# A change to a kernel

A Trainium2 kernel in raw Bass. Each change is traced through the code before it is run; then its result is given, and at the end why.

## The inputs

From the reference program:

~~~python
D_MODEL = 1024
BATCH = 1
SEQ = 1024
DEPTH = 1
DEC_BATCH = 8
DEC_SEQ = 4
PAST_LEN = 8192
PAGE_SIZE = 128
N_META = 16
CONV_CH = D_MODEL // 2
SCONV_K = 3
GDN_HEADS = 4
GDN_DK = 128
GDN_DV = 128
GDN_CONV_K = 4
CHUNK = 64
FFN_HIDDEN = 4 * D_MODEL
EPS = 1e-6
QKV_W = GDN_HEADS * (2 * GDN_DK + GDN_DV)
O_B = 0
O_C = O_B + CONV_CH
O_H = O_C + CONV_CH
O_QKV = O_H + CONV_CH
O_G = O_QKV + QKV_W
O_A = O_G + GDN_HEADS * GDN_DV
O_BETA = O_A + GDN_HEADS
IN_W = O_BETA + GDN_HEADS
MIX_W = CONV_CH + GDN_HEADS * GDN_DV
kernel_name = 'hymba_shortconv_gated_deltanet_step'
_drawn_inputs = setup_inputs
def setup_inputs(seed: int = 0) -> dict:
    key = jax.random.key(seed)
    ks = jax.random.split(key, 20)
    nrm = jax.random.normal
    f32 = jnp.float32
    x_prompt = nrm(ks[0], (BATCH, SEQ, D_MODEL), f32)
    x_sample = nrm(ks[1], (DEC_BATCH, DEC_SEQ, D_MODEL), f32)
    state_conv_a = nrm(ks[2], (DEPTH, DEC_BATCH, SCONV_K - 1, CONV_CH), f32)
    state_conv_qkv = nrm(ks[3], (DEPTH, DEC_BATCH, GDN_CONV_K - 1, QKV_W), f32)
    state_ssm = 0.3 * nrm(ks[4], (DEPTH, DEC_BATCH, GDN_HEADS, GDN_DK, GDN_DV), f32)
    meta_tokens = nrm(ks[5], (N_META, D_MODEL), f32)
    norm_mix = 1.0 + 0.02 * nrm(ks[6], (DEPTH, D_MODEL), f32)
    w_in = nrm(ks[7], (DEPTH, D_MODEL, IN_W), f32) * D_MODEL ** -0.5
    conv_a_w = nrm(ks[8], (DEPTH, SCONV_K, CONV_CH), f32) * SCONV_K ** -0.5
    conv_qkv_w = nrm(ks[9], (DEPTH, GDN_CONV_K, QKV_W), f32) * GDN_CONV_K ** -0.5
    a_log = jnp.log(jax.random.uniform(ks[10], (DEPTH, GDN_HEADS), f32, 1.0, 16.0))
    dt = jnp.exp(jax.random.uniform(ks[11], (DEPTH, GDN_HEADS), f32, np.log(1e-3), np.log(1e-1)))
    dt_bias = dt + jnp.log(-jnp.expm1(-dt))
    gdn_norm = 1.0 + 0.02 * nrm(ks[12], (DEPTH, GDN_DV), f32)
    w_out = nrm(ks[13], (DEPTH, MIX_W, D_MODEL), f32) * MIX_W ** -0.5
    norm_ffn = 1.0 + 0.02 * nrm(ks[14], (DEPTH, D_MODEL), f32)
    w_up = nrm(ks[15], (DEPTH, D_MODEL, FFN_HIDDEN), f32) * D_MODEL ** -0.5
    w_down = nrm(ks[16], (DEPTH, FFN_HIDDEN, D_MODEL), f32) * FFN_HIDDEN ** -0.5
    norm_final = 1.0 + 0.02 * nrm(ks[17], (D_MODEL,), f32)
    return {'x_prompt': x_prompt, 'x_sample': x_sample, 'state_conv_a': state_conv_a,
            'state_conv_qkv': state_conv_qkv, 'state_ssm': state_ssm, 'meta_tokens': meta_tokens,
            'norm_mix': norm_mix, 'w_in': w_in, 'conv_a_w': conv_a_w, 'conv_qkv_w': conv_qkv_w,
            'a_log': a_log, 'dt_bias': dt_bias, 'gdn_norm': gdn_norm, 'w_out': w_out,
            'norm_ffn': norm_ffn, 'w_up': w_up, 'w_down': w_down, 'norm_final': norm_final}
def setup_inputs(seed=0):
    import zlib
    import numpy as np
    out = dict(_drawn_inputs(seed))
    spreads = {}
    factors = {'gdn_norm': 8.0, 'norm_ffn': 3.591, 'norm_final': 2.87}
    for name, (base, spread) in spreads.items():
        noise = np.random.default_rng([zlib.crc32(name.encode()), seed]).standard_normal(out[name].shape)
        drawn = base * np.exp(spread * noise) if base else spread * noise
        out[name] = __import__('jax').numpy.asarray(drawn.astype(out[name].dtype))
    for name, factor in factors.items():
        out[name] = (out[name] * factor).astype(out[name].dtype)
    return out
~~~

## The kernel

This version passes the check below. Parts that the changes do not touch are left out, as marked.

~~~python
from contextlib import ExitStack
import numpy as np
import concourse.bass as bass
from concourse import mybir
ALU = mybir.AluOpType
ACT = mybir.ActivationFunctionType
AX = mybir.AxisListType
F32 = mybir.dt.float32
F32R = mybir.dt.float32r
P = 128
D = 1024
KT = D // P
SEQ, META, NSEQ, LSEQ = 1024, 16, 8, 4
NH = 4
# ... lines 15 to 20 left out
NT = 1 + SEQ // P
# ... lines 22 to 31 left out
SOLVED, SOLVED_SMALL = 32, 16
# ... lines 33 to 75 left out
def build(nc, x_prompt, x_sample, state_conv_a, state_conv_qkv, state_ssm, meta_tokens, norm_mix, w_in,
# ... lines 77 to 80 left out
    with ctx:
# ... lines 82 to 93 left out
        def place(name, shape, dt, offset):
            return nc.alloc_sbuf_tensor_at(name, shape, dt, offset=offset)
        def small(name, shape):
# ... lines 97 to 101 left out
            assert at["small"] <= 229368, name
            return t
        def sem(name):
            return ctx.enter_context(nc.semaphore(name))
        ps_pair = [ctx.enter_context(nc.psum_tensor(f"banks{i}", [P, 2, 512], F32)) for i in range(4)]
        ps = [ps_pair[i // 2][:, i % 2, :] for i in range(8)]
        xh = place("xn_high", [P, KT, TOK], F32R, R1)
        xl = place("xn_low", [P, KT, TOK], F32R, R1 + KT * SLOT)
        kf = place("k_feat", [P, NH, TOK], F32, RK)
        vf = place("v_feat", [P, NH, TOK], F32, RK + 16 * SLOT)
        qf = place("q_feat", [P, NH, TOK], F32, RQ)
        ya_h = place("ya_high", [P, NH, TOK], F32R, RYA)
        ya_l = place("ya_low", [P, NH, TOK], F32R, RYA + 4 * SLOT)
        yb_h = place("yb_high", [P, NH, TOK], F32R, RK + 4 * SLOT)
        yb_l = place("yb_low", [P, NH, TOK], F32R, RK)
        hT = place("hT", [P, KT, TOK], F32, RK + 16 * SLOT)
        hg_h = place("hg_high", [P, KT, TOK], F32R, R1)
        hg_l = place("hg_low", [P, KT, TOK], F32R, R1 + KT * SLOT)
        OPB = 2 * (FB // 2) * HALF * 4
        op_h = {x: place(f"op_high_{x}", [P, FB // 2, HALF], F32R, RK + OPB * i) for i, x in enumerate(OPS)}
        op_l = {x: place(f"op_low_{x}", [P, FB // 2, HALF], F32R, RK + OPB * i + OPB // 2) for i, x in enumerate(OPS)}
        w_raw = [place(f"w_raw{i}", [P, KT, P], F32, RING + 4096 * i) for i in range(2)]
        w_h = [place(f"w_high{i}", [P, KT, P], F32R, RING + 4096 * (2 + i)) for i in range(2)]
        w_l = [place(f"w_low{i}", [P, KT, P], F32R, RING + 4096 * (4 + i)) for i in range(2)]
        w_pair = [place(f"w_pair{i}", [P, FB, 2 * P], F32, RING + 4096 * i) for i in range(2)]
        z = [place(f"conv_row{i}", [P, ZB // 4], F32, RZ + ZB * i) for i in range(2)]
        x_big = place("x_tok", [P, NT - 1, D], F32, RYA)
        x_small = place("x_tok0", [P, D], F32, RZ)
        square_out = place("square_out", [P, D], F32, RK)
        rows_q = place("rows_q", [28, QKVW], F32, RG)
        rows_a = place("rows_a", [19, CONV], F32, RG + 6144)
        rows_n = place("rows_n", [16, P], F32, RG + 8192)
        ab_raw = place("ab_raw", [P, KT, 8], F32, RG + 3 * SLOT)
        ab_w = place("ab_w", [P, KT, 16], F32R, RG + 3 * SLOT + 256)
        abT = place("abT", [16, TOK], F32, RK + 4 * SLOT)
        sq = [place(f"squares{i}", [P, TOK], F32, RYA + i * SLOT) for i in range(2)]
        sq_h = [place(f"squares_high{i}", [P, TOK], F32R, RYA + (2 + i) * SLOT) for i in range(2)]
        sq_l = [place(f"squares_low{i}", [P, TOK], F32R, RYA + (4 + i) * SLOT) for i in range(2)]
        NROW = 3 * NH
        pick = place("pick", [P, 2 * NROW], F32R, RYA + 6 * SLOT)
        ssr = place("ss_rows", [NROW, 3 * P], F32, RYA + 7 * SLOT)
        cm = small("c_main", [P, 2 * P + 2 * C0 + 2 * NH])
        eye, upper = cm[:, 0:P], cm[:, P:2 * P]
        upper_s, same_s = cm[0:C0, 2 * P:2 * P + C0], cm[0:C0, 2 * P + C0:2 * P + 2 * C0]
        fold_ab = cm[0:16, 2 * P + 2 * C0:]
        one = small("one", [P, 1])
        mhalf = small("minus_half", [P, 1])
        tq = small("tq", [P, QKVW // P, 28])
        ta = small("ta", [P, CONV // P, 19])
        tn = small("tn", [P, 16])
        gn = small("gdn_norm_col", [P, 1])
        al = small("a_log_b", [P, NH])
        dtb = small("dt_bias_b", [P, NH])
        last_in = [small(f"last_in{i}", [P, 27]) for i in range(2)]
        last_out = [small(f"last_out{i}", [27, P]) for i in range(2)]
        ssx = small("ssx", [P, NT])
        rx = small("rx", [P, NT])
        ab = small("ab", [P, NT, 2 * NH])
        sc = {n: small(n, [P, NT, NH]) for n in
              ("g", "beta", "gneg", "eg", "egl", "eglb", "nk", "rk", "c", "p", "kd_s", "rq_s", "sso", "fo", "tmp")}
        g_seq = small("g_seq", [P, NSEQ, NH])
        eg_seq = small("eg_seq", [P, NSEQ, NH])
# ... lines 164 to 174 stand in the diff
        assert FREE + 7 * HB + 1024 <= R1
        lev = {k: cg[:, P // 2 * i:P // 2 * (i + 1)] for i, k in enumerate(LEVELS)}
# ... lines 177 to 183 stand in the diff
        inverse0 = place("inverse0", [NB0, SB0], F32, FREE + 6 * HB + 4 * SB0)
        outer0 = place("outer0", [NB0, SB0 // 4], F32, FREE + 2 * HB)
        Dm = [place(f"decay{i}", [P, NH * P], F32, RG + i * HB) for i in range(2)]
        At_s = [place(f"At_spilled{i}", [P, NH * P], F32, RG + (2 + i) * HB) for i in range(2)]
        gate = [place(f"gate_row{i}", [P, TOK], F32, RG + i * SLOT) for i in range(2)]
        vn = place("vn", [P, NH * P], F32, RG + 2 * SLOT)
        wn = place("wn", [P, NH * P], F32, RG + 2 * SLOT + HB)
        pb = {k: place(f"pairs{k}", [P, NH * P], F32, RG + 2 * SLOT + (2 + i) * HB) for i, k in enumerate(LEVELS)}
        ahead_small = place("ahead_small", [P, C0], F32, RG + 2 * SLOT + 4 * HB)
        assert 4 * HB + 4 * C0 <= 2 * SLOT
        qk0 = place("qk0", [C0, NH * C0], F32, RG + 2 * SLOT + HB)
        RV = RK + 16 * SLOT
        vnew = place("v_new", [P, NH * P], F32, RV)
        ob = place("o_tok", [P, NH * P], F32, RV + HB)
        t1 = place("qs_scaled", [P, NH * P], F32, RV + 2 * HB)
        ybt = place("yb_full", [P, NH, P], F32, RV + 3 * HB)
        S = place("S", [P, NH * P], F32, RV + 4 * HB)
        vt = place("v_tile", [P, NH, P], F32, RV + 5 * HB)
        gt = [place(f"gate_tile{i}", [P, NH, P], F32, RV + (6 + i) * HB) for i in range(2)]
        assert 8 * HB <= 4 * SLOT
        SSs = [place(f"S_sample{i}", [P, 2, NSEQ, P], F32, RYA + (2 + 4 * i) * SLOT) for i in range(2)]
        vm = [place(f"v_masked{i}", [C0, NSEQ, P], F32, RYA + (1 + 4 * i) * SLOT) for i in range(2)]
        wsT = place("ws_feat", [P, NH, C0], F32, RYA)
        qsT = place("qs_feat", [P, NH, C0], F32, RYA + HC)
        wq = place("wq_sample", [P, NH, NSEQ, 2 * LSEQ], F32, RYA + 2 * HC)
        Y0 = place("Y_t0", [C0, NH * C0], F32, RYA + 2 * HC + 1024)
        assert 3 * HC + 1024 <= SLOT
        kd0 = place("kd_t0", [C0, NH * P], F32, RYA + 4 * SLOT)
        v_meta = place("v_meta", [C0, NH * P], F32, RYA + 4 * SLOT + HB)
        def scratch(name, shape):
            return nc.dram_tensor(name, shape, F32, kind="Internal").ap()
        BP = SOLVED * P + SOLVED
        BP0 = SOLVED_SMALL * C0 + SOLVED_SMALL
        At_d, X_d, Y_d = [scratch(n, [(NT - 1) * NH * P // SOLVED, BP]) for n in ("At_kept", "X_kept", "Y_kept")]
        At0_d, Y0_d = [scratch(n, [NB0, BP0]) for n in ("At0_kept", "Y0_kept")]
        D_d = scratch("decay_kept", [NT - 1, P, NH * P])
# ... lines 220 to 226 stand in the diff
            [RK + NP * OPB, RK + NP * OPB + ROW, FREE, FREE + ROW, FREE + 2 * ROW, RZ])]
        assert NP * OPB + 2 * ROW <= 16 * SLOT and ROW <= NT * P * 4
        s_tmp = [place(f"w_sum{i}", [P, FB // 2, P], F32, FREE + 3 * ROW + 1024 * i) for i in range(2)]
        assert FREE + 3 * ROW + 2048 <= R1
        u_h = place("u_last_high", [P, FB, KEPT], F32R, R1)
        u_l = place("u_last_low", [P, FB, KEPT], F32R, R1 + FB * ROW)
        wx_h = [place(f"w_last_high{i}", [P, FB, 2 * P], F32R, R1 + 2 * FB * ROW + 8192 * i) for i in range(PAIRS)]
        wx_l = [place(f"w_last_low{i}", [P, FB, 2 * P], F32R, R1 + 2 * FB * ROW + 8192 * i + 4096) for i in range(PAIRS)]
        assert 2 * FB * ROW + 8192 * PAIRS <= 16 * SLOT
        nfin = place("norm_final_b", [P, D], F32, RK)
        yt = [place(f"y_tok{i}", [P, D], F32, RK + 4096 * (1 + i)) for i in range(NY)]
        assert 4096 * (1 + NY) <= NP * OPB
        LAST_GROUPS = (1, 2, 0)
        FIN = [t for g in LAST_GROUPS for t in GTILES[g]]
        def fin_bank(r):
            return 0 if r == NT - 1 else 4 + 2 * (r % 2)
        O_BANK, S_BANK, L_BANK, M_BANK = 4, 5, 6, 7
        s_norm = sem("s_norm"); s_row = sem("s_row"); s_xin = [sem(f"s_xin{i}") for i in range(5)]; s_const = sem("s_const")
        x_sq = sem("x_sq"); x_pow = sem("x_pow"); x_ms = sem("x_ms"); x_scaled = sem("x_scaled")
        x_turned = sem("x_turned"); x_high = sem("x_high"); x_low = sem("x_low")
        set_ones = sem("set_ones"); rows_turned = sem("rows_turned"); rows_kept = sem("rows_kept")
        ab_hi = sem("ab_hi"); ab_lo = sem("ab_lo"); ab_made = sem("ab_made"); ab_kept = sem("ab_kept")
        ab_turned = sem("ab_turned"); ab_tok = sem("ab_tok"); ab_act = sem("ab_act"); g_ready = sem("g_ready")
        g_summed = sem("g_summed"); g_kept = sem("g_kept"); g_exp = sem("g_exp")
        w_load = [sem("w_load0"), sem("w_load1")]
        w_high = sem("w_high"); w_low = sem("w_low"); acc_done = sem("acc_done")
        acc_read_act = sem("acc_read_act"); acc_read_dve = sem("acc_read_dve")
        z_hist = sem("z_hist"); conv_done = sem("conv_done"); silu_done = sem("silu_done")
        last_cols = sem("last_cols"); last_turned = sem("last_turned"); last_kept = sem("last_kept")
        last_sent = [sem("last_sent0"), sem("last_sent1")]
        ya_high_s = sem("ya_high_s")
        ya_low_s = sem("ya_low_s")
        sq_full = sem("sq_full"); sq_high = sem("sq_high"); sq_low = sem("sq_low"); pick_set = sem("pick_set")
        ss_rows = sem("ss_rows"); ss_turned = sem("ss_turned"); ss_done = sem("ss_done")
        norms_mid = sem("norms_mid"); norms_root = sem("norms_root"); norms_done = sem("norms_done")
        s_levels = sem("s_levels"); s_ahead = sem("s_ahead"); s_states = sem("s_states")
        g_rows = sem("g_rows"); g_diff = sem("g_diff"); d_exp = sem("d_exp"); kk_made = sem("kk_made"); kk_kept = sem("kk_kept")
        d_sent = [sem("d_sent0"), sem("d_sent1")]; at_sent = [sem("at_sent0"), sem("at_sent1")]
        gathered = sem("gathered"); gathered0 = sem("gathered0"); inverse_set = sem("inverse_set")
        solved = sem("solved"); solved_turned = sem("solved_turned"); solved0 = sem("solved0")
        pb_zero = sem("pb_zero"); zeroed = sem("zeroed")
        x_sent = sem("x_sent"); y_sent = sem("y_sent"); y0_sent = sem("y0_sent"); y0_load = sem("y0_load")
        v_sent = sem("v_sent"); gate_sent = [sem("gate_sent0"), sem("gate_sent1")]
        at_load = sem("at_load"); x_load = sem("x_load"); y_load = [sem("y_load0"), sem("y_load1")]
        d_load = sem("d_load"); v_load = sem("v_load"); gate_load = [sem("gate_load0"), sem("gate_load1")]
        p_made = sem("p_made"); p_kept = sem("p_kept"); xy_made = sem("xy_made"); xy_kept = sem("xy_kept")
        k_turned = sem("k_turned"); k_kept = sem("k_kept"); qk_made = sem("qk_made"); qk_kept = sem("qk_kept")
        v_turned = sem("v_turned"); vn_kept = sem("vn_kept"); w_made = sem("w_made"); w_kept = sem("w_kept")
        v_made = sem("v_made"); qs_made = sem("qs_made"); v_kept = sem("v_kept"); qs_kept = sem("qs_kept")
        os_made = sem("os_made"); s_kept = sem("s_kept"); o_kept = sem("o_kept"); o_sq = sem("o_sq"); o_ms = sem("o_ms")
        o_pow = sem("o_pow"); o_normed = sem("o_normed"); o_turned = sem("o_turned"); o_read = sem("o_read")
        yb_full_s = sem("yb_full_s"); yb_high_s = sem("yb_high_s"); yb_low_s = sem("yb_low_s")
        q_beside = sem("q_beside"); ws_kept = sem("ws_kept"); meta_kept = sem("meta_kept")
        sample_made = sem("sample_made")
        ss_decayed = sem("ss_decayed"); vm_made = sem("vm_made"); ss_made = sem("ss_made"); ss_kept = sem("ss_kept")
        x_slice = [sem("x_slice0"), sem("x_slice1")]; x_slice_t = sem("x_slice_t"); x_slice_kept = sem("x_slice_kept")
        hg_high_s = sem("hg_high_s"); hg_low_s = sem("hg_low_s"); h_sq = sem("h_sq")
        h_sum = sem("h_sum"); rstd_b = sem("rstd_b"); rstd_mid = sem("rstd_mid")
        t_made = sem("t_made"); s_made = sem("s_made")
        u_full = sem("u_full"); u_high_s = sem("u_high_s"); u_low_s = sem("u_low_s")
        fin_const = sem("fin_const"); fin_turned = sem("fin_turned"); fin_sq = sem("fin_sq"); fin_ms = sem("fin_ms")
# ... lines 288 to 422 left out
        def kept_tile(d, t):
            n = NH * P // SOLVED
# ... lines 425 to 428 left out
        def kept_blocks(d, size, width):
            return d[:, 0:size * width].rearrange("n (i c) -> n i c", c=width)[:, :, 0:size]
# ... lines 431 to 433 left out
        SOLVE = {30: 3, 31: 3, 32: 3, 33: 3, 34: 3, 35: 3, 36: 5, 37: 5, 38: 3}
        TILE0 = {"k": 30, "w": 35, "sample": (36, 37), "v": 39, "use": 40, "next": 41, "states": 42, "turn": 46, "gate": 50}
# ... lines 436 to 455 left out
        def _(sp):
# ... lines 457 to 467 left out
                    src = w_out_v[:, :, P * (n - N_IN):P * (n - N_IN + 1)]
                sp.dma_start(w_raw[n % 2][:, :, :], src).then_inc(w_load[n % 2], 16)
            def send_last(n):
                kind, i, _ = IN_TILES[n]
                m = last_index(n)
                sp.wait_ge(last_kept, m + 1)
                if kind == "H":
                    sp.dma_start(new_a_sample.rearrange("l b r c -> (l b r) c")[:, P * i:P * i + P],
                                 last_out[m % 2][0:16, :]).then_inc(last_sent[m % 2], 16)
                    sp.dma_start(new_a_prompt.rearrange("l b r c -> (l b r) c")[:, P * i:P * i + P],
                                 last_out[m % 2][16:18, :]).then_inc(last_sent[m % 2], 16)
                else:
                    c = {"q": 0, "k": NH * P, "v": 2 * NH * P}[kind] + P * i
                    sp.dma_start(new_qkv_sample.rearrange("l b r c -> (l b r) c")[:, c:c + P],
                                 last_out[m % 2][0:24, :]).then_inc(last_sent[m % 2], 16)
                    sp.dma_start(new_qkv_prompt.rearrange("l b r c -> (l b r) c")[:, c:c + P],
                                 last_out[m % 2][24:27, :]).then_inc(last_sent[m % 2], 16)
            def slice_x(f):
                if f == 0:
                    sp.wait_ge(w_made, NT)
                elif f == 1:
                    sp.wait_ge(ya_low_s, NH)
                else:
                    sp.wait_ge(x_slice_t, 3 * f)
                cols, dst = slice(P * f, P * f + P), xs if f else xs0
                sp.dma_start(dst[0:NS, 0, :], xs_v[:, cols]).then_inc(x_slice[f % 2], 16)
                sp.dma_start(dst[:, 1:NT, :], xp_v[:, :, cols]).then_inc(x_slice[f % 2], 16)
            def spill_decay(t):
                sp.wait_ge(d_exp, t + 1)
                sp.dma_start(D_d[t - 1], Dm[t % 2][:, :]).then_inc(d_sent[t % 2], 16)
            def spill_at(t):
                c = rows(t)
                sp.wait_ge(kk_kept, t + 1)
                sp.dma_start(kept_tile(At_d, t) if t else kept_tile0(At0_d),
                             h3(heads(At_s[t % 2], c))).then_inc(at_sent[t % 2], 16)
            def gather(t):
                sp.wait_ge(at_sent[t % 2], 16 * (t // 2 + 1))
                if t == 0:
                    sp.dma_start(blocks0[:, :].rearrange("n (j i) -> n j i", i=SOLVED_SMALL),
                                 kept_blocks(At0_d, SOLVED_SMALL, C0)).then_inc(gathered0, 16)
                else:
                    n = NH * P // SOLVED
                    r = slice(n * (t - 1), n * t)
                    sp.dma_start(blocks[r, :].rearrange("n (j i) -> n j i", i=SOLVED),
                                 kept_blocks(At_d[r, :], SOLVED, P)).then_inc(gathered, 16)
            def step(u):
                n, g = u // 3, u % 3
                if g == 0 and n == 1:
                    sp.dma_start(cg[:, :], c_gdn[:, 0:P]).then_inc(s_levels, 16)
                    sp.dma_start(ahead_big[:, :], c_gdn[:, P:2 * P]).then_inc(s_ahead, 16)
                    sp.dma_start(ahead_small[:, :], c_gdn[:, 2 * P:2 * P + C0]).then_inc(s_ahead, 16)
                    sp.wait_ge(pb_zero, 2)
                    sp.dma_start(kept_tile0(Y0_d), h3(pb[6][0:C0, 0:NH * C0])).then_inc(zeroed, 16)
                if g == 1 and 2 <= n < NT + 1:
                    sp.dma_start(kept_tile(X_d, n - 1), h3(pb[6][:, :])).then_inc(zeroed, 16)
                    sp.dma_start(kept_tile(Y_d, n - 1), h3(pb[6][:, :])).then_inc(zeroed, 16)
                if KK_AT <= u < KK_AT + NT:
                    t = u - KK_AT
                    if t:
                        spill_decay(t)
                    spill_at(t)
                    if t:
# ... lines 530 to 535 stand in the diff
                    sp.dma_start(kept_blocks(Y0_d, SOLVED_SMALL, C0),
                                 blocks0[:, :].rearrange("n (j i) -> n j i", i=SOLVED_SMALL)).then_inc(y0_sent, 16)
                if u == TILE0["k"]:
                    sp.wait_ge(norms_mid, 2)
                    for h in range(NH):
                        sp.dma_start(SSs[h // 2][:, h % 2, :, :], ssm_v[:, h, :, :]).then_inc(s_states, 16)
                    sp.wait_ge(y0_sent, 16)
                    sp.dma_start(h3(Y0[:, :]), kept_tile0(Y0_d)).then_inc(y0_load, 16)
                if g == 2 and n >= 9 and IN_TILES[n - 1][0] == "v":
                    h = IN_TILES[n - 1][1]
                    sp.wait_ge(silu_done, n)
                    sp.dma_start(v_d[h], vf[:, h, :]).then_inc(v_sent, 16)
                if g == 2 and n >= 1 and n - 1 < LAST_LAST and has_last(n - 1):
                    send_last(n - 1)
                if g == 2 and IN_TILES[n][0] == "gate":
# ... lines 551 to 565 stand in the diff
                    sp.dma_start(ssm_out_v[:, h, :, :], SSs[h // 2][:, h % 2, :, :]).then_inc(out_sent, 16)
                if u == LAST_PREPARED:
                    slice_x(0)
                if u - 1 in TURN_H:
                    send_last(TURN_H[u - 1])
            for n in range(N_IN + 3):
                load(n)
                if n == 0:
                    sp.dma_start(x_big[:, 2:5, :], xp_v[:, 2:5, :]).then_inc(s_xin[3], 16)
                    sp.dma_start(x_big[:, 5:8, :], xp_v[:, 5:8, :]).then_inc(s_xin[4], 16)
                if n >= 3:
                    for u in range(3 * (n - 3), 3 * (n - 3) + 3):
                        step(u)
            for n in range(N_IN + 3, N_MIX):
                if n == N_IN + 4:
                    sp.wait_ge(s_kept, NT)
                    sp.dma_start(new_ssm_prompt.rearrange("l b h d e -> d (l b h) e"), h3(S[:, :])).then_inc(s_out, 16)
                if n > N_IN + 3:
                    slice_x(n - N_IN - 3)
                load(n)
            for f in range(N_MIX - N_IN - 3, N_OUT):
                slice_x(f)
            def load_item(n, b, i, down):
                sp.wait_ge(w_low, splits_before(n - 1))
                if down:
                    sp.dma_start(w_pair[n % 2][:, :, :], w_down_v[:, FB * b:FB * b + FB, 2 * P * i:2 * P * i + 2 * P])\
                      .then_inc(w_load[n % 2], 16)
                else:
                    c = P * (FB * b + i)
                    sp.dma_start(w_raw[n % 2][:, :, :], w_up_v[:, :, c:c + P]).then_inc(w_load[n % 2], 16)
            for i in range(FB):
                load_item(up_item(0, i), 0, i, False)
            for b in range(NB - 1):
                for i in range(FB):
                    load_item(up_item(b + 1, i), b + 1, i, False)
                for pair in range(PAIRS):
                    load_item(down_item(b, pair), b, pair, True)
            for pair in range(PAIRS):
                load_item(down_item(NB - 1, pair), NB - 1, pair, True)
            sp.wait_ge(acc_done, done(LAST0 - 1))
            sp.dma_start(nfin[:, :], norm_final.rearrange("(a n) -> a n", a=1).to_broadcast([P, D])).then_inc(fin_const, 16)
            for r, t in enumerate(FIN):
                sp.wait_ge(fin_y, r + 1)
                if t == 0:
                    sp.dma_start(y_sample.rearrange("b s n -> (b s) n"), yt[r % NY][0:NS, :]).then_inc(fin_sent[r % NY], 16)
                else:
                    sp.dma_start(y_prompt[0, P * (t - 1):P * t, :], yt[r % NY][:, :]).then_inc(fin_sent[r % NY], 16)
            for i in range(NY):
                sp.wait_ge(fin_sent[i], 16 * len(range(i, NT, NY)))
            sp.wait_ge(out_sent, 16 * NH)
            sp.wait_ge(s_out, 16)
            for i in range(2):
                sp.wait_ge(last_sent[i], 32 * len(range(i, N_LAST, 2)))
        @block.gpsimd
        def _(pool):
            pool.memset(one[:, :], 1.0).then_inc(set_ones, 1)
            pool.memset(mhalf[:, :], -0.5).then_inc(set_ones, 1)
            pool.memset(ab[:, :, :], 0.0).then_inc(set_ones, 1)
            pool.wait_ge(set_ones, 3)
            def x_power(t):
                pool.wait_ge(x_ms, t + 1)
                pool.tensor_tensor(rx[0:rows(t), t:t + 1], ssx[0:rows(t), t:t + 1], mhalf[0:rows(t), :],
# ... lines 628 to 680 left out
            def identities():
                pool.memset(inverse[:, :], 0.0).then_inc(inverse_set, 1)
                pool.memset(inverse0[:, :], 0.0).then_inc(inverse_set, 1)
                pool.wait_ge(inverse_set, 2)
                pool.memset(inverse[:, 0:SB:SOLVED + 1], 1.0).then_inc(inverse_set, 1)
# ... lines 686 to 705 left out
            for n in range(N_IN):
# ... lines 707 to 720 left out
                for u in range(3 * n, 3 * n + 3):
                    t, s = round_step(u)
                    if u == TILE0["k"]:
                        beside()
                    if u == TILE0["sample"][-1]:
                        decay_states(0)
                        decay_states(1)
                    if u == TILE0["use"]:
                        decay_states(2)
                        decay_states(3)
                    if u == TILE0["states"]:
# ... lines 732 to 795 left out
        def _(act):
# ... lines 797 to 859 left out
                act.activation(sq[j % 2][:, :], src, ACT.Square).then_inc(sq_full, 1)
                act.wait_ge(sq_full, j + 1)
                if j >= 2:
                    act.wait_ge(ss_done, j - 1)
                act.activation(sq_h[j % 2][:, :], sq[j % 2][:, :], ACT.Copy).then_inc(sq_high, 1)
            def norm_roots(i):
                n = sc[("nk", "rq_s")[i]]
                act.wait_ge(norms_mid, i + 1)
                act.activation(n[:, :, :], n[:, :, :], ACT.Sqrt).then_inc(norms_root, 1)
            def evict(n, g):
                kind, i, _ = IN_TILES[n]
                c0, w = GROUPS[g]
                bank = in_bank(n, g)
                if kind in ("k", "q", "v"):
                    zb = z[n % 2]
                    dst = {"k": kf, "q": qf, "v": vf}[kind][:, i, :]
                    now = tq[:, {"q": 0, "k": NH, "v": 2 * NH}[kind] + i, 27:28]
                    if g == 0 and n == 0:
                        act.wait_ge(x_sq, NT)
                        act.wait_ge(rows_kept, 3)
                    if g == 0 and n == 4:
                        act.wait_ge(ab_turned, 1)
                    if g == 0 and n == 0:
                        act.wait_ge(x_turned, 24)
                    elif g == 0 and n >= 2:
                        act.wait_ge(conv_done, n - 1)
                        act.wait_ge(last_cols, n - 1)
                    act.wait_ge(acc_done, 3 * n + g + 1)
                    if g == 0:
                        act.activation(zb[:, 0:56].rearrange("p (b r) -> p b r", r=7)[:, :, 3:7],
                                       bank[:, 0:NS].rearrange("p (b r) -> p b r", r=LSEQ), ACT.Copy)
                        act.activation(zb[:, 59:59 + w - NS], bank[:, NS:w], ACT.Copy)
                    else:
                        act.activation(zb[:, 59 + c0 - NS:59 + c0 - NS + w], bank[:, 0:w], ACT.Copy)
                    act.activation(dst[:, c0:c0 + w], bank[:, 0:w], ACT.Copy, scale=now).then_inc(acc_read_act, 1)
                if kind == "gate":
                    if i == 0 and g == 0:
                        for b in range(2):
                            act.wait_ge(d_sent[b], 16 * (NT // 2))
                            act.wait_ge(at_sent[b], 16 * (NT // 2 + 1 - b))
                    if i >= 2 and g == 0:
                        act.wait_ge(gate_sent[i % 2], 16 * (i // 2))
                    act.wait_ge(acc_done, 3 * n + g + 1)
                    act.activation(gate[i % 2][:, c0:c0 + w], bank[:, 0:w], ACT.Silu).then_inc(acc_read_act, 1)
                if kind == "C":
                    if i == 0:
                        act.wait_ge(conv_done, 3 * NH)
                        act.wait_ge(last_cols, 3 * NH)
                    else:
                        act.wait_ge(acc_read_dve, dve_reads_to(n))
                    act.wait_ge(acc_done, 3 * n + g + 1)
                    act.activation(z[0][:, c0:c0 + w], bank[:, 0:w], ACT.Copy).then_inc(acc_read_act, 1)
            def conv_high(n, g):
                i = IN_TILES[n][1]
                c0, w = KEPT_GROUPS[g]
                if i == 2 and g == 0:
                    act.wait_ge(out_sent, 16 * NH)
                act.wait_ge(acc_read_dve, dve_reads_to(n) + g + 1)
                act.activation(ya_h[:, i, c0:c0 + w], z[1][:, c0:c0 + w], ACT.Copy).then_inc(ya_high_s, 1)
            def decay_exp(t):
                c, d = rows(t), Dm[t % 2] if t else qk0
                act.wait_ge(g_diff, t + 1)
# ... lines 922 to 933 stand in the diff
                act.dma_start(qk[:, :], D_d[t - 1]).then_inc(d_load, 16)
            def load_v(t):
                o, c = tile_cols(t)
                if t == 1:
                    act.wait_ge(v_sent, 16 * NH)
                    act.wait_ge(v_turned, 1)
                act.dma_start(vt[:, :, :], v_d[:, :, o:o + c].rearrange("h p c -> p h c")).then_inc(v_load, 16)
            def load_gate(t):
                o, c = tile_cols(t)
                if t == 0:
                    act.wait_ge(v_sent, 16 * NH)
                    act.wait_ge(v_turned, 1)
                    for b in range(2):
                        act.wait_ge(gate_sent[b], 32)
                act.dma_start(gt[t % 2][:, :, 0:c], gate_d[:, :, o:o + c].rearrange("h p c -> p h c"))\
                   .then_inc(gate_load[t % 2], 16)
            def keep_v_scaled(t):
                c = rows(t)
                act.wait_ge(v_turned, t + 1)
                if t:
                    act.wait_ge(v_made, t)
                for h in range(NH):
                    hs = slice(P * h, P * h + P)
                    ins = act.activation(vn[0:c, hs], ps[M_BANK if t else O_BANK][0:c, hs], ACT.Copy,
                                         scale=sc["nk"][0:c, t, h:h + 1])
                ins.then_inc(vn_kept, 1)
            def keep_w(t):
                act.wait_ge(w_made, t + 1)
                if t == 0:
                    act.wait_ge(q_beside, 1)
                    made = ps[O_BANK][:, 0:NH * C0].rearrange("p (h i) -> p h i", h=NH)[:, :, 0:NS]
                    act.activation(wq[:, :, :, 0:LSEQ], made.rearrange("p h (b r) -> p h b r", r=LSEQ), ACT.Copy,
                                   scale=-1.0).then_inc(w_kept, 1)
                else:
                    act.wait_ge(v_made, t)
                    act.activation(wn[:, :], ps[L_BANK][:, :], ACT.Copy, scale=-1.0).then_inc(w_kept, 1)
            def o_square(t):
                c = rows(t)
                act.wait_ge(o_kept, t + 1)
                for h in range(NH):
                    ins = act.activation(t1[0:c, P * h:P * h + P], ob[0:c, P * h:P * h + P], ACT.Square,
                                         scale=sc["rq_s"][0:c, t, h:h + 1], accum_out=sc["sso"][0:c, t, h:h + 1])
                ins.then_inc(o_sq, 1)
            def yb_high(t):
                c0, c = kept_cols(t)
                act.wait_ge(yb_full_s, t + 1)
                act.activation(yb_h[:, :, c0:c0 + c], ybt[:, :, 0:c], ACT.Copy).then_inc(yb_high_s, 1)
            def tile0_step(u):
                if u == TILE0["w"]:
                    keep_w(0)
# ... lines 984 to 995 stand in the diff
            def round_part(t, s):
                a = t - 1
                if s == 2:
                    if a:
                        o_square(a)
                    if 2 <= t < NT:
                        load_decay(t)
                    if t + 1 < NT:
                        load_turned(t + 1)
                if s == 4 and a:
                    yb_high(a)
                    if a + 2 < NT:
                        load_gate(a + 2)
                if s == 5 and t < NT:
                    keep_w(t)
                    keep_v_scaled(t)
                    if t + 1 < NT:
                        load_solved(t + 1)
                        load_v(t + 1)
            for n in range(N_IN):
                kind, i, _ = IN_TILES[n]
                if 0 < n:
                    split_high(n + 1)
                for g in range(3):
                    u = 3 * n + g
                    if kind not in ("H", "B"):
                        evict(n, g)
                    if u == 6:
                        ab_exps()
                    if u == 10:
                        g_exps()
                    if ROWS_AT <= u < ROWS_AT + NT:
                        decay_exp(u - ROWS_AT)
                    if u in (17, 29):
                        norm_roots(0 if u == 17 else 1)
                    tile0_step(u)
                    t, s = round_step(u)
                    if s:
                        round_part(t, s)
                    if u == TILE0["gate"] - 2:
                        load_gate(0)
                        load_gate(1)
                    if g == 1 and 2 * NH < n <= 3 * NH:
                        silu(n - 1)
                    if g == 2 and 1 <= n <= 2 * NH:
                        silu(n - 1)
                        square(n - 1)
                    if kind == "B":
                        conv_high(n, g)
            def keep_slice(f, g):
                c0, w = KEPT_GROUPS[g]
                m = 3 * f + g
                act.wait_ge(x_slice_t, m + 1)
                if m == 12:
                    act.wait_ge(s_out, 16)
                act.activation(hT[:, hrow(f), c0:c0 + w], ps[6 + m % 2][:, 0:w], ACT.Copy).then_inc(x_slice_kept, 1)
            def out_high(f, g):
                c0, w = KEPT_GROUPS[g]
                n = N_IN + f
                act.wait_ge(acc_read_dve, dve_reads_to(n) + g + 1)
                act.activation(hg_h[:, f, c0:c0 + w], hT[:, hrow(f), c0:c0 + w], ACT.Copy,
# ... lines 1057 to 1118 left out
        def _(pe):
# ... lines 1120 to 1255 left out
            def level_p(t, k):
# ... lines 1257 to 1266 left out
                for h in range(NH):
                    hs = slice(P * h, P * h + P)
                    ins = pe.matmul(ps[L_BANK][:, hs], At[:, hs], X[:, hs], start=True, stop=True)
                ins.then_inc(p_made, 1)
            def level_xy(t, k):
# ... lines 1272 to 1276 left out
                for h in range(NH):
                    hs = slice(P * h, P * h + P)
                    if not last:
                        pe.matmul(ps[L_BANK][:, hs], Y[t % 2][:, hs], pb[k][:, hs], start=True, stop=False)
                    ins = pe.matmul(ps[L_BANK][:, hs], pb[k][:, hs], Y[t % 2][:, hs], start=last, stop=True)
                ins.then_inc(xy_made, 1)
            def use_state(t):
# ... lines 1284 to 1293 left out
                for h in range(NH):
                    hs = slice(P * h, P * h + P)
                    pe.matmul(ps[O_BANK][:, hs], Y[t % 2][:, hs], vn[:, hs], start=True, stop=False)
# ... lines 1297 to 1302 left out
            def next_state(t):
# ... lines 1304 to 1309 left out
                for h in range(NH):
                    hs = slice(P * h, P * h + P)
                    ins = pe.matmul(ps[O_BANK][:, hs], qk[:, hs], vnew[:, hs], start=True, stop=True)
# ... lines 1313 to 1378 left out
            def tile0_step(u):
                if u == TILE0["k"]:
# ... lines 1381 to 1383 left out
                if u == TILE0["w"]:
# ... lines 1385 to 1387 left out
                if u in TILE0["sample"]:
                    sample_products(TILE0["sample"].index(u))
                if u == TILE0["v"]:
                    turn_v0()
                if u == TILE0["use"]:
                    use_state0()
                if u == TILE0["next"]:
                    next_state0()
                if TILE0["states"] <= u < TILE0["states"] + NH:
                    sample_states(u - TILE0["states"])
                if u == TILE0["turn"]:
                    turn_o(0)
            def round_part(t, s):
# ... lines 1401 to 1424 left out
                if s == 5 and t < NT:
                    pe.wait_ge(xy_kept, len(LEVELS) * t)
                    make_w(t, L_BANK, Y[t % 2])
# ... lines 1428 to 1463 left out
            def turn_slice(f, g):
# ... lines 1465 to 1473 left out
                for t in GTILES[g]:
                    o, c = kept_cols(t)
                    o -= KEPT_GROUPS[g][0]
                    ins = pe.transpose(ps[6 + m % 2][:, o:o + c],
                                       (xs if f else xs0)[0:c, t, :], eye[0:c, 0:c])
# ... lines 1479 to 1601 left out
        def _(dve):
# ... lines 1603 to 1820 left out
            def small_solve(part):
# ... lines 1822 to 1827 left out
                if part:
                    turn_blocks(blocks0, inverse0, SOLVED_SMALL).then_inc(solved0, 1)
            def solve(u):
                j0 = sum(c for v, c in SOLVE.items() if v < u)
                if j0 == 0:
                    dve.wait_ge(gathered, 16 * (NT - 1))
                for j in range(j0, j0 + SOLVE[u]):
                    ins = solve_step(blocks, inverse, outer, SOLVED, j)
                    if j < SOLVED - 2:
                        link(ins)
                if j == SOLVED - 2:
                    ins.then_inc(solved, 1)
                    dve.wait_ge(solved, 1)
                    turn_blocks(blocks, inverse, SOLVED).then_inc(solved_turned, 1)
# ... lines 1842 to 1851 left out
            def keep_qk(t):
# ... lines 1853 to 1855 left out
                d, bank = (qk, M_BANK) if t else (qk0, S_BANK)
                scaled_product(d, ps[bank], rk, d, rows(t), t).then_inc(qk_kept, 1)
            def keep_p(t, k):
                m, b = len(LEVELS) * (t - 1) + LEVELS.index(k), 2 ** k
                dve.wait_ge(p_made, m + 1)
                if t == 1:
                    dve.wait_ge(s_levels, 16)
                    dve.wait_ge(zeroed, 16 * (2 * NT - 1))
# ... lines 1864 to 1867 left out
            def keep_xy(t, k):
# ... lines 1869 to 1871 left out
                if k != LEVELS[-1]:
                    xf = first(X[:, :], b)
                    dve.tensor_tensor(xf, xf, first(made, b), ALU.subtract)
                ys = second(Y[t % 2][:, :], b)
# ... lines 1876 to 1945 left out
            def tile0_step(u):
                if u == TILE0["k"]:
                    keep_k(0, O_BANK, kd0)
                    keep_qk(0)
                if u == TILE0["sample"][-1]:
# ... lines 1951 to 1956 left out
                if u == TILE0["use"]:
# ... lines 1958 to 1961 left out
                if u == TILE0["next"]:
# ... lines 1963 to 1965 left out
                if TILE0["states"] <= u < TILE0["states"] + NH:
                    h = u - TILE0["states"]
# ... lines 1968 to 1973 left out
                if u == TILE0["turn"]:
                    keep_o0()
                if u == TILE0["gate"]:
# ... lines 1977 to 2007 left out
            for n in range(N_IN):
                kind, i, _ = IN_TILES[n]
                for g in range(3):
# ... lines 2011 to 2054 left out
                    if u in SOLVE:
# ... lines 2056 to 2197 left out
~~~

## The check

Each version is built for the chip and then run in the instruction-level simulator with its race detector on. The run must end, and the outputs must be finite and agree with the reference within bounds. A version can fail by a data race, a semaphore race, a deadlock, NaN or inf, wrong values, a read of memory that it has not written, or a refusal by the build. The simulator fills memory that was never written with NaN and refuses most reads of bytes that still belong to an earlier tile.

## Change 1, to the kernel above

~~~diff
--- before.py
+++ after.py
@@ -164,11 +164,11 @@
         HB = NH * P * 4
         HC = NH * C0 * 4
         FREE = 1152
-        At = place("At", [P, NH * P], F32, FREE)
-        X = place("X", [P, NH * P], F32, FREE + HB)
-        qk = place("qk", [P, NH * P], F32, FREE + 3 * HB)
-        Y = [place(f"Y{i}", [P, NH * P], F32, FREE + (4 + i) * HB) for i in range(2)]
+        qk = place("qk", [P, NH * P], F32, FREE)
+        Y = [place(f"Y{i}", [P, NH * P], F32, FREE + (1 + 3 * i) * HB) for i in range(2)]
         kg = place("kg", [P, NH * P], F32, FREE + 2 * HB)
+        X = place("X", [P, NH * P], F32, FREE + 3 * HB)
+        At = place("At", [P, NH * P], F32, FREE + 5 * HB)
         kd = place("kd", [P, NH * P], F32, FREE + 6 * HB)
         cg = place("c_levels", [P, P], F32, FREE + 7 * HB)
         ahead_big = place("ahead_big", [P, P], F32, FREE + 7 * HB + 512)
@@ -177,7 +177,7 @@
         SB = SOLVED * SOLVED
         blocks = place("blocks", [P, SB], F32, FREE)
         inverse = place("inverse", [P, SB], F32, FREE + 3 * HB)
-        outer = place("outer", [P, SB // 4], F32, FREE + 5 * HB)
+        outer = ps[7][:, 0:SB // 4]
         NB0 = NH * C0 // SOLVED_SMALL
         SB0 = SOLVED_SMALL * SOLVED_SMALL
         blocks0 = place("blocks0", [NB0, SB0], F32, FREE + 6 * HB)
@@ -220,7 +220,8 @@
         v_d = scratch("v_kept_rows", [NH, P, TOK])
         gate_d = scratch("gate_kept_rows", [NH, P, TOK])
         xs = place("x_slice", [P, NT, P], F32, RZ)
-        xs0 = place("x_slice0", [P, NT, P], F32, FREE)
+        xs0 = place("x_slice0", [P, NT, P], F32, FREE + 2 * HB)
+        assert NT * P * 4 <= 3 * HB
         hsq = place("h_squares", [P, TOK], F32, RZ + NT * P * 4)
         ROW = KEPT * 4
         u_row = [place(f"u_row{i}", [P, KEPT], F32, a) for i, a in enumerate(
@@ -530,6 +531,14 @@
                         gather(t - 1)
                 if u == KK_AT + NT:
                     gather(NT - 1)
+                if u == max(SOLVE):
+                    sp.wait_ge(solved, 1)
+                    sp.wait_ge(zeroed, 16 * (2 * NT - 1))
+                    sp.dma_start(kept_blocks(X_d, SOLVED, P),
+                                 inverse[:, :].rearrange("n (j i) -> n j i", i=SOLVED)).then_inc(x_sent, 16)
+                    sp.wait_ge(solved_turned, 1)
+                    sp.dma_start(kept_blocks(Y_d, SOLVED, P),
+                                 blocks[:, :].rearrange("n (j i) -> n j i", i=SOLVED)).then_inc(y_sent, 16)
                 if u == SMALL_SOLVE[-1]:
                     sp.wait_ge(solved0, 1)
                     sp.wait_ge(zeroed, 16 * (2 * NT - 1))
@@ -551,15 +560,6 @@
                     h = IN_TILES[n][1]
                     sp.wait_ge(acc_read_act, 3 * n + 3)
                     sp.dma_start(gate_d[h], gate[h % 2][:, :]).then_inc(gate_sent[h % 2], 16)
-                if u == max(SOLVE):
-                    sp.wait_ge(solved, 1)
-                    sp.wait_ge(zeroed, 16 * (2 * NT - 1))
-                    sp.dma_start(kept_blocks(X_d, SOLVED, P),
-                                 inverse[:, :].rearrange("n (j i) -> n j i", i=SOLVED)).then_inc(x_sent, 16)
-                    sp.wait_ge(solved_turned, 1)
-                    sp.wait_ge(zeroed, 16 * (2 * NT - 1))
-                    sp.dma_start(kept_blocks(Y_d, SOLVED, P),
-                                 blocks[:, :].rearrange("n (j i) -> n j i", i=SOLVED)).then_inc(y_sent, 16)
                 if TILE0["states"] <= u < TILE0["states"] + NH:
                     h = u - TILE0["states"]
                     sp.wait_ge(ss_kept, 2 * (h + 1))
@@ -922,12 +922,15 @@
                 act.activation(heads(d, c), heads(d, c), ACT.Exp).then_inc(d_exp, 1)
             def load_solved(t):
                 if t == 1:
-                    act.wait_ge(x_sent, 16)
-                    act.wait_ge(y_sent, 16)
+                    act.wait_ge(solved0, 1)
                 act.wait_ge(at_sent[t % 2], 16 * (t // 2 + 1))
                 act.dma_start(h3(At[:, :]), kept_tile(At_d, t)).then_inc(at_load, 16)
+                if t == 1:
+                    act.wait_ge(x_sent, 16)
                 act.dma_start(h3(X[:, :]), kept_tile(X_d, t)).then_inc(x_load, 16)
             def load_turned(t):
+                if t <= 2:
+                    act.wait_ge(y_sent, 16)
                 act.dma_start(h3(Y[t % 2][:, :]), kept_tile(Y_d, t)).then_inc(y_load[t % 2], 16)
             def load_decay(t):
                 act.wait_ge(d_sent[t % 2], 16 * ((t + 1) // 2))
@@ -984,12 +987,13 @@
                 if u == TILE0["v"]:
                     act.wait_ge(norms_done, 2)
                     keep_v_scaled(0)
-                if u == TILE0["next"]:
-                    o_square(0)
+                if u == TILE0["use"]:
                     load_solved(1)
                     load_turned(1)
                     load_decay(1)
                     load_v(1)
+                if u == TILE0["next"]:
+                    o_square(0)
                 if u == TILE0["gate"]:
                     yb_high(0)
                     load_gate(2)
~~~

### Trace

1. The diff, hunk by hunk.
 - `At`, `X`, `qk`, `Y`, `kg`, `kd` in units of HB = 4·128·4 = 2048 bytes from FREE: old At 0, X 1, kg 2, qk 3, Y0 4, Y1 5, kd 6; new qk 0, Y0 1, kg 2, X 3, Y1 4, At 5, kd 6.
 - `outer` leaves SBUF slot 5 for PSUM bank 7, columns 0 to 255.
 - `xs0` moves from slot 0 to slot 2, with an assert.
 - SP: the X_d and Y_d stores of `u == max(SOLVE)` = 38 move ahead of the small-solve, state and gate blocks; one duplicate `zeroed` wait goes.
 - `load_solved(1)`: waits `solved0` before At and `x_sent` before X. `load_turned(t)` waits `y_sent` for t ≤ 2.
 - Act: the four loads for tile 1 move from u = 41 to u = 40; `o_square(0)` stays at 41.

2. Layout sums. blocks has SB = 1024 floats, 4096 bytes: slots 0 and 1, now shared with qk and Y0. inverse is slots 3 and 4, now shared with X and Y1. Slot 5 held the old outer and now holds At. No two live tiles of the new set share a slot among themselves. `xs0` is 9·128·4 = 4608 ≤ 6144, so the assert holds; it covers kg, X and the first 512 bytes of Y1.

3. Is bank 7 legal for outer? VectorE can read and write PSUM in fp32, and 256 floats are half a bank. The Trainium skill's PSUM page allows one PSUM tensor input per VectorE instruction; `solve_step` is left out, but outer is the only PSUM operand passed to it. `place` returned a handle and `ps[7][:, 0:SB // 4]` is an access pattern, sliced like other `ps` entries. Does any other engine touch bank 7 between u = 30 and 38? The printed users of M_BANK are t ≥ 1 (`ps[M_BANK if t else O_BANK]`, `(qk, M_BANK) if t`), after tile 0. The banks of `sample_products` and of the last-column transposes are left out, so this stays open and unclaimed.

4. Does xs0 overwrite Y1 too early? `slice_x(0)` waits `w_made` 9, the make_w(8) increment at round 8, step 5. Y1 last holds Y of t = 7, read by `use_state(7)` for `v_made` 8. The step of `use_state` is left out, but its vn is kept at round 7, step 5, and `o_square(a)` sits at round 8, step 2, needing its result, so the matmuls precede make_w(8). The skill says matmuls complete in program order, so `w_made` 9 covers them. kg was already covered by the old xs0, and X has finished by `xy_kept`, which make_w(8) awaits. This closes.

5. Does the earlier store block hang? SP at step 38 waits `solved` 1, `zeroed` 16·17 and `solved_turned` 1. DVE gives the two solve counts at u = 38; zeroed comes from SP's own earlier stores (steps up to n = 9). Act reaches u = 40 and stalls on `x_sent` and `y_sent`, which need only DVE's u = 38 and SP's step 38. The gate store after it needs `acc_read_act` 39, given at act u = 38. Nothing printed waits for act's u = 40 first. The removed second `zeroed` wait repeats one just above it on the same queue.

6. At's load: slot 5. Its old tenant outer has left. Source At_d is covered by `at_sent[1]` ≥ 16·(1//2+1) = 16. The added `solved0` wait can be met: SP itself waits `y0_sent` 16 at u = 30, so the small solve ends by then. This also means `solved0` says nothing of the large solve's end at u = 38.

7. qk, Y0 and Y1 loads. At u = 40 act issues `load_solved(1)` (waiting `x_sent`), then `load_turned(1)` (waiting `y_sent`), then `load_decay(1)`. Y1 in slot 4 and qk in slot 0 therefore start after both stores landed; y_sent follows `solved_turned`, so the DVE copy is also over. `load_turned(2)` into Y0, slot 1, waits y_sent again. These close.

8. X's load, slot 3 = first half of inverse. Who still reads inverse? The DVE lines at j == SOLVED − 2:
 `ins.then_inc(solved, 1)`; `dve.wait_ge(solved, 1)`; `turn_blocks(blocks, inverse, SOLVED).then_inc(solved_turned, 1)`.
 The body of turn_blocks is left out, but Y_d is stored from blocks after `solved_turned` and X_d from inverse after `solved`, so it reads inverse and writes blocks. SP stores X after `solved` only: `sp.wait_ge(solved, 1)`, then the DMA with `x_sent`. That DMA and turn_blocks both read inverse and run beside each other; `x_sent` = 16 says nothing of turn_blocks.
 Act: `act.wait_ge(x_sent, 16)`, then `act.dma_start(h3(X[:, :]), ...)` writes slot 3. The `y_sent` wait comes after, in `load_turned`. Formerly both waits stood ahead of every load, and X lay in blocks. So is the write over inverse ordered after the read by turn_blocks?

9. Other edges that might order them. Act before this point at u = 40: `solved0` (by u = 30), `at_sent`, `norms_done`, `v_turned` 1 (PE, u = 39), `acc_done` 41 for the gate tile. Gates are tiles 12 to 15, since `load_gate(0)` at u = 48 needs all four sent; their banks are emptied by act, so that path has no DVE read. DVE's step-37 work may sit behind `v_turned`, but it precedes u = 38. One path remains: PE's tile 13 needs `w_low` for that tile, produced by GpSimd's split. Where that split stands relative to the u = 38 solve is left out. Were it after turn_blocks, `acc_done` 41 would imply the turn. Act splits the high part of tile 13 at the start of n = 12, and SP's `load(15)`, which precedes step 36, presumably needs that buffer free, so an early split is the more plausible reading; then no edge exists.
 By time, a small-run DMA of 512 KiB takes longer than a 1024-element DVE copy, so values likely stay right; the lack of order remains.

10. Source of the X and v loads. X_d is read after `x_sent`; Y_d after `y_sent`; D_d after `d_sent`. `load_v(1)` waits `v_sent` 64 and `v_turned` 1, both available at u = 40. `o_square(0)` reads ob after `o_kept` and is unaffected.

11. Weighing. The printed lines give X's load only `x_sent`, while turn_blocks reads the same bytes up to `solved_turned`: a write after read between a DMA and VectorE. It is unordered unless a left-out split happens to supply an edge. The use of bank 7 as scratch carries a second, smaller risk, of the same class. The forecast is a data race over `inverse` and X in slot 3.

Verdict before the run: it fails with a data race (chance of passing: 29 in 100).

### Result

The version failed with a data race.

~~~text
RaceCondition: Single-core race (core 0)
WRITE(X_139) without proper synchronization with prior op READ(inverse_145) which is DVE instruction #349, but this WRITE is only synchronized with DVE instructions through #348. The current op is SDMA packets on HWDGE queue of Activation (qActDynamicHW) engines 0,1,2,3,4,5,6,7,8,9,10,11,12,13,14,15 (#12 on engine 0).
Prior Instruction I-13961 : DVE TensorCopy wait:S[solved]>=1 out=[dt.float32@blocks_144_set:[[1024, 128], [1, 1024]]] in=[dt.float32@inverse_145_set:[[1024, 128], [1, 32], [32, 32]]]  update:S[solved_turned]++1
Current Instruction I-2343 : ACT DMACopy wait:S[x_sent]>=16 out=[dt.float32@X_139_set:[[512, 128], [128, 4], [1, 128]]] in=[dt.float32@X_kept_set:[[128, 128], [16512, 4], [1, 128]]] queue=qActDynamicHW mode=Copy oob_is_err=True cce_op=AluOpType.bypass single_packet=False ant_dge_precooked=True  update:S[x_load]+=16
~~~

## Trying a fix

Steps 8 and 9 found this: `X_139` is slot 3, the first half of `inverse_145`. DVE instruction #349 is `turn_blocks`, which increments `solved_turned`; the Act load waits only for `x_sent` and is ordered through #348, the last instruction before it. The load needs that missing count too.

~~~diff
--- before.py
+++ after.py
@@ -928,4 +928,5 @@
                 if t == 1:
                     act.wait_ge(x_sent, 16)
+                    act.wait_ge(solved_turned, 1)
                 act.dma_start(h3(X[:, :]), kept_tile(X_d, t)).then_inc(x_load, 16)
             def load_turned(t):
~~~

`solved_turned` reaches 1 when DVE has finished reading `inverse`, so the X load follows both of its readers: `x_sent` covers the store. DVE gives that count at step 38 and SP already waits for it, so no new deadlock should arise. At still loads ahead of these waits, and the layout stays. The remaining risk is a hidden race over bank 7 as `outer`, or over the moved `xs0`; both rest partly on lines left out. Chance of passing: 83 in 100.

The patched version passed the check.

The run confirms that the named write now follows the read; the patched version was not run on a chip. The patch cures the fault and gives up only the overlap of X's load with the turn; At's early load stays.

## Why change 1 failed

The deciding rule comes from the check: a DMA's write must be ordered after every earlier read of its bytes, and a store's completion does not cover a compute read beside it. Before the change X lay over `blocks`, and `x_sent` and `y_sent` were both awaited ahead of every load. On a chip nothing orders the two either; whether X's data could land before the short copy finishes is not run.

The trace in hindsight. Step 8 decided it: it found the exact pair and asked the right question. Step 9 left one doubt, an edge from a left-out split; the message settles it, since the write is synchronized with DVE only up to the instruction before the read. Step 9's placement of that split and its "values likely stay right" were guesses.

Step 4 is false in "kg was already covered by the old xs0": the old 4608 bytes from `FREE` reached only kg's first 512 bytes, while the new placement covers all 2048.

Step 3's open question about bank 7 rested on left-out lines; the patched version keeps that use, and the check found no fault there.

To carry over. When a change moves a DMA destination onto a buffer with several readers, or splits the waits ahead of that load, check that the write is ordered after each reader's completion, for instance by a wait on it or on something that follows it, as `y_sent` follows `solved_turned`; a store's completion does not cover a compute read running beside it.
